# A change to a kernel

A Trainium2 kernel in raw Bass. Each change is traced through the code before it is run; then its result is given, and at the end why.

## The inputs

From the reference program:

~~~python
D_MODEL = 1024
BATCH = 1
SEQ = 512
DEPTH = 1
GRID_W = 64
Q_BLOCK = 128
ROPE_THETA = 10000.0
EPS = 1e-6
H_A = 8
QK_NOPE = 64
QK_ROPE = 32
V_DIM_A = 64
Q_LORA = 256
KV_LORA = 128
H_B = 8
KV_B = 2
HD_B = 64
D_FF = 4 * D_MODEL
PLE_DIM = 256
IN_SPLITS = [Q_LORA, KV_LORA + QK_ROPE, H_B * HD_B, KV_B * HD_B, KV_B * HD_B, D_MODEL, D_MODEL]
D_IN = sum(IN_SPLITS)
DEPTH_2 = 2
N_A_LAYERS = DEPTH_2 // 2
N_B_LAYERS = DEPTH_2 - N_A_LAYERS
GDN_HEADS = 8
GDN_DK = 128
GDN_DV = 128
GDN_QK_WIDTH = GDN_HEADS * GDN_DK
GDN_V_WIDTH = GDN_HEADS * GDN_DV
GDN_CONV = 4
GDN_CHUNK = 64
GDN_IN_WIDTH = 2 * GDN_QK_WIDTH + 2 * GDN_V_WIDTH + 2 * GDN_HEADS
FOX_HEADS = 16
FOX_HD = 64
FOX_WIDTH = FOX_HEADS * FOX_HD
FOX_QBLOCK = 128
KV_WIDTH = 2 * FOX_WIDTH + FOX_HEADS
D_FF_2 = int(math.ceil(8 * D_MODEL / 3 / 256) * 256)
RMS_EPS = 1e-6
_drawn_inputs = setup_inputs
def setup_inputs(seed=0):
    out = dict(first_inputs(seed))
    for name, value in second_inputs(seed + 1).items():
        if name != "x":
            out[name + "_2"] = value
    return out
def setup_inputs(seed=0):
    import zlib
    import numpy as np
    out = dict(_drawn_inputs(seed))
    spreads = {}
    factors = {'g_mix': 4.895, 'g_qa': 8.0, 'g_kva': 5.612, 'g_qn': 8.0, 'g_kn': 8.0, 'g_ple': 25.83}
    for name, (base, spread) in spreads.items():
        noise = np.random.default_rng([zlib.crc32(name.encode()), seed]).standard_normal(out[name].shape)
        drawn = base * np.exp(spread * noise) if base else spread * noise
        out[name] = __import__('jax').numpy.asarray(drawn.astype(out[name].dtype))
    for name, factor in factors.items():
        out[name] = (out[name] * factor).astype(out[name].dtype)
    return out
~~~

## The kernel

This version passes the check below. Parts that the changes do not touch are left out, as marked.

~~~python
import numpy as np
P = 128
T = 512
TT = T // P
D = 1024
DT = D // P
EPS = 1e-6
GRID_W = 64
ROPE_THETA = 10000.0
HEADS = 8
NOPE, ROPE, DV_A = 64, 32, 64
DQ_A = NOPE + ROPE
# ... lines 13 to 50 left out
        at, n = CONST_AT[name]
# ... lines 52 to 73 left out
        at = NOPE + half * (ROPE // 2)
# ... lines 75 to 90 left out
class Stage:
# ... lines 92 to 94 left out
    def sem(self, name):
        s = self.stack.enter_context(self.nc.semaphore(f"{self.label}_{name}"))
        self.sems.append(s)
        return s
    def sbuf(self, name, shape, dtype):
        return self.stack.enter_context(self.nc.sbuf_tensor(f"{self.label}_{name}", shape, dtype))
# ... lines 101 to 114 left out
class Weights:
# ... lines 116 to 141 left out
    def load(self, sp, chunk, item, i):
        kt, cols, source, _ = item
        if chunk.first >= 2:
            sp.wait_ge(self.low_ready, chunk.number - 1)
        sp.dma_start(self.raw[:, chunk.slot, 0:kt * cols].rearrange("p (k c) -> p k c", k=kt),
                     source(i)).then_inc(self.loaded[chunk.slot], 16)
# ... lines 148 to 159 left out
    def shifted(items, by):
        def later(source):
            return lambda i: source(i + by)
        return [(kt, cols, later(source), count) for kt, cols, source, count in items]
    def after_two(self, segments):
        rest, head, need = [], [], 2
# ... lines 166 to 183 left out
        at = names.index(name)
# ... lines 185 to 204 left out
        at = self.tiles_before[chunk.first + by]
# ... lines 206 to 233 left out
def weight_plan(w):
    import concourse.bass as bass
    def cols(matrix, kt, n, at, tiles=2):
        view = matrix.rearrange("(k p) c -> p k c", p=P)
        return (kt, n, lambda i: view[:, :, bass.ds(at(i), n)], tiles)
    def rows(matrix, at):
        view = matrix.rearrange("(k p) c -> p k c", p=P)
        return (2, D, lambda i: view[:, bass.ds(at(i), 2), :], DT)
    def halves(matrix, n, at, half):
        view = matrix.rearrange("(k p) c -> p k c", p=P)
        return (4, n, lambda i: view[:, 4 * half:4 * half + 4, bass.ds(at(i), n)], TT)
# ... lines 245 to 253 left out
    def d1(t0, step):
        return rows(down, lambda i: i * (2 * step) + 2 * t0)
    def swiglu(layer):
# ... lines 257 to 261 left out
        def d(t0, step):
            return rows(outer, lambda i: i * (2 * step) + 2 * t0)
        return [once(g(0, 0), u(0, 0)), (5, [g(1, 2), u(1, 2), d(0, 2), g(2, 2), u(2, 2), d(1, 2)]), once(d(10, 0))]
    gdn, kv = w["gdn_w_in_2"][0], w["w_kv_2"]
    return [
# ... lines 267 to 271 left out
        ("latent_up", [once(cols(qb, 2, HEADS * DQ_A, lambda i: 0, HEADS), cols(kvb, 1, D, lambda i: 0, HEADS + TT))]),
# ... lines 273 to 287 left out
def build_program(nc, w, constants, tables, out, stop=None):
# ... lines 289 to 293 left out
    ds = bass.ds
# ... lines 295 to 308 left out
    with ctx:
# ... lines 310 to 327 left out
        with stage("init") as s:
            rows_in = s.sbuf("gain_rows", [P, P], f32)
            x_rows = s.sbuf("x_rows", [P, TT, D], f32)
            loaded, gains_in, x_in = s.sem("const_loaded"), s.sem("gains_loaded"), s.sem("x_loaded")
            zeroed, turned, copied = s.sem("gain_rows_zeroed"), s.sem("turned"), s.sem("copied")
# ... lines 333 to 381 left out
        class Norm:
            def __init__(self, s, source, tiles, gain_at, split=None, plain=None, add_to=None, given=False,
                         sum_next=False):
                self.source, self.tiles, self.gain_at, self.split = source, tiles, gain_at, split
# ... lines 386 to 390 left out
                (self.squared, self.accumulated, self.summed, self.mean, self.root, self.rstd, self.spread,
                 self.scaled, self.high_done, self.low_even, self.low_odd, self.added) = [s.sem("norm_" + n) for n in (
# ... lines 393 to 397 left out
            def square(self, act, n, source, t):
# ... lines 399 to 403 left out
                nc.scalar.activation(target, source[:, t, :], ACT.Square).then_inc(self.squared, 1)
# ... lines 405 to 413 left out
            def scalar(self, act):
                if not self.given:
                    for t in range(self.tiles):
                        self.square(act, t, self.source, t)
# ... lines 418 to 441 left out
            def vector(self, dve):
# ... lines 443 to 452 left out
                for t in range(tiles + 2):
                    if t < tiles:
# ... lines 455 to 460 left out
                        nc.vector.scalar_tensor_tensor(out=target, in0=self.source[:, t, :], scalar=self.gain_at(t),
# ... lines 462 to 492 left out
        def linear(label, turns, act_in, finish_scalar=None, finish_vector=None, norm=None):
            start = weights.start[label]
            tiles0 = weights.tiles_before[start]
            with stage(label) as s:
                norm = norm and norm(s)
                scalar_done, bank_free = s.sem("scalar_done"), s.sem("bank_free")
                both = finish_scalar is not None and finish_vector is not None
                handed = s.sbuf("handed", [P, 2, T], f32) if both else None
                with nc.Block() as block:
# ... lines 502 to 510 left out
                    def _(pe):
                        if norm is not None:
                            norm.tensor(pe)
                        with pe.Fori(0, turns) as i:
                            for c in range(2):
# ... lines 516 to 518 left out
                                for j in (2 * c, 2 * c + 1):
                                    pe.wait_ge(bank_free, i * 4 + (j + 1))
                                    sl = slice((j % 2) * P, (j % 2 + 1) * P)
# ... lines 522 to 555 left out
        def block_one():
# ... lines 557 to 561 left out
            with attn:
                def keep(name, shape, dtype=f32):
                    return attn.enter_context(nc.sbuf_tensor(name, shape, dtype))
                q_a = keep("q_a", [P, HEADS, T])
                k_a = keep("k_a", [P, HEADS, T])
                v_a = keep("v_a", [P, TT, HEADS * DV_A])
# ... lines 568 to 583 left out
                attention("attn_a", HEADS // 2, split, 0, q_a, k_a, v_a, DQ_A, DV_A, "latent")
                attention("attn_b", HEADS // 2, split, HEADS // 2, qk_b, qk_b, v_b, HD_B, HD_B, "grouped")
            drain_check("attn", lambda sp: sp.dma_start(
                out[0].rearrange("(p a) (c t) -> p (a c) t", a=4, c=2), split[:, 0, :, :].bitcast(f32)))
            with nc.sbuf_tensor("merged", [P, 2, DT, T], f32r) as merged:
                merge(split, gates, merged)
                def add_to_x(bank, _, tile):
                    return nc.vector.tensor_tensor(out=x[:, ds(tile, 1), :], in0=psum[:, bank:bank + 1, :],
                                                   in1=x[:, ds(tile, 1), :], op=ALU.add)
# ... lines 593 to 602 left out
        def mixer_in(norm, split, gates, q_lat, kv_lat, qk_b, v_b, k_pe):
            start = weights.start["mixer_in"]
            last_gate = 2 * DT
            with stage("mixer_in") as s:
                norm = norm(s)
                gate_bank_free, bank_free = s.sem("gate_bank_free"), s.sem("bank_free")
                lower, upper = slice(0, HD_B), slice(HD_B, P)
                whole = slice(0, P)
# ... lines 611 to 613 left out
                with nc.Block() as block:
# ... lines 615 to 622 left out
                    def _(pe):
                        norm.tensor(pe)
                        with pe.Fori(0, 4) as i:
                            for c in range(2):
# ... lines 627 to 629 left out
                                for j in (2 * c, 2 * c + 1):
                                    pe.wait_ge(gate_bank_free, i * 4 + (j + 1))
                                    sl = slice((j % 2) * P, (j % 2 + 1) * P)
# ... lines 633 to 669 left out
                    def _(act):
                        norm.scalar(act)
                        act.sem_inc(gate_bank_free, 4)
                        with act.Fori(0, 4) as i:
                            for c in range(2):
                                weights.split_high(act, Chunk(start + c + 1, i, 2))
                                for j in (2 * c, 2 * c + 1):
                                    act.wait_ge(weights.products, i * 4 + (j + 1))
                                    nc.scalar.activation(gates[:, ds(i * 4 + j, 1), :], psum[:, j:j + 1, :], ACT.Tanh,
# ... lines 679 to 682 left out
                    def _(dve):
                        norm.vector(dve)
                        for n, target in enumerate(targets):
                            dve.wait_ge(weights.products, last_gate + n + 1)
                            for to, rows in target:
                                source = psum[rows, 4 + n % 4, :]
                                if n == 7:
                                    source = source.rearrange("p (j c) -> p j c", j=TT)
                                last = nc.vector.tensor_copy(to, source)
                            last.then_inc(bank_free, 1)
        def latent_up(q_split, kv_split, q_a, k_a, v_a):
            start = weights.start["latent_up"]
            tiles0 = weights.tiles_before[start]
            with stage("latent_up") as s:
                bank_free = s.sem("bank_free")
                with nc.Block() as block:
# ... lines 699 to 709 left out
                    def _(pe):
# ... lines 711 to 713 left out
                        for h in range(HEADS):
# ... lines 715 to 724 left out
                        latent = (kv_split[:, 0, 0, :], kv_split[:, 1, 0, :])
                        for h in range(HEADS):
                            pe.wait_ge(bank_free, tile - 3)
                            at = h * (NOPE + DV_A)
                            last = product(psum[:, tile % 4, :], [y[:, 0, at:at + P] for y in parts],
                                           latent, True, True)
                            last.then_inc(weights.products, 1)
                            tile += 1
                        for j in range(TT):
                            pe.wait_ge(bank_free, tile - 3)
                            last = product(psum[:, tile % 4, :].rearrange("p (h c) -> p h c", h=HEADS),
                                           [y[:, j * P:(j + 1) * P] for y in latent],
                                           [y[:, 0, :].rearrange("p (h c) -> p h c", h=HEADS)[:, :, NOPE:NOPE + DV_A]
# ... lines 738 to 741 left out
                    def _(dve):
                        tile = 0
                        for target, rows in ((q_a, DQ_A), (k_a, NOPE)):
                            for h in range(HEADS):
                                dve.wait_ge(weights.products, tiles0 + tile + 1)
                                nc.vector.tensor_copy(target[0:rows, h, :], psum[0:rows, tile % 4, :]).then_inc(bank_free, 1)
# ... lines 748 to 752 left out
        def rope_and_norms(q_a, k_a, k_pe, qk_b):
            with stage("rope") as s:
# ... lines 755 to 758 left out
                table_in, squared, summed, mean, root, rstd = [s.sem(n) for n in (
                    "table_in", "squared", "summed", "mean", "root", "rstd")]
                spread, normed, rotated, rotation_read = [s.sem(n) for n in (
                    "spread", "normed", "rotated", "rotation_read")]
                scaled, key_roped, turned_ready = s.sem("scaled"), s.sem("key_roped"), s.sem("turned_ready")
                in_place = s.sem("in_place")
                n_a = HEADS + 1
                jobs = [(q_a[0:DQ_A, h, :], DQ_A, 0, DQ_A ** -0.5) for h in range(HEADS)]
                jobs += [(k_pe[:], P, 0, 1.0)]
                jobs += [(qk_b[:, n, :], P, 2, HD_B ** -0.5 if n < 4 else 1.0) for n in range(6)]
                with nc.Block() as block:
# ... lines 770 to 781 left out
                    def _(pe):
# ... lines 783 to 789 left out
                        def rotate_tile(n):
                            tile, rows, _, _ = jobs[n]
                            if n >= 2:
                                pe.wait_ge(rotation_read, n - 1)
                            nc.tensor.matmul(psum[0:rows, 1 + n % 2, :], rotate[0:rows, 0:rows], tile,
# ... lines 795 to 812 left out
                    def _(dve):
# ... lines 814 to 819 left out
                        def rope_tile(n):
                            tile, rows, at, scale = jobs[n]
                            buffer = turned[0:rows, n % 2, :]
# ... lines 823 to 825 left out
                            nc.vector.scalar_tensor_tensor(out=buffer, in0=psum[0:rows, 1 + n % 2, :], scalar=scale,
                                                           in1=table[0:rows, at + 1, :], op0=ALU.mult,
                                                           op1=ALU.mult).then_inc(rotation_read, 1)
                            nc.vector.scalar_tensor_tensor(out=tile, in0=tile, scalar=scale, in1=table[0:rows, at, :],
# ... lines 830 to 833 left out
                        for n in range(HEADS + 1):
                            rope_tile(n)
                        for n in range(6):
                            dve.wait_ge(spread, n + 1)
                            tile = qk_b[:, n, :]
                            nc.vector.scalar_tensor_tensor(out=tile, in0=tile, scalar=gain("g_qn" if n < 4 else "g_kn"),
                                                           in1=psum[:, 3 + n % 2, :], op0=ALU.mult,
                                                           op1=ALU.mult).then_inc(normed, 1)
                        for n in range(n_a, n_a + 6):
                            rope_tile(n)
                    @block.gpsimd
                    def _(pool):
                        pool.wait_ge(in_place, n_a)
                        for h in range(HEADS):
                            nc.gpsimd.tensor_copy(k_a[NOPE:DQ_A, h, :], k_pe[NOPE:DQ_A, :])
        class Pair:
            def __init__(self, first, i=None):
                self.first, self.i, self.parity = first, i, first % 2
            def count(self, each, plus=0):
                if self.i is None:
                    return self.first * each + plus
                return self.i * (2 * each) + (self.first * each + plus)
            def following(self):
                return Pair(self.first + 1, self.i)
            def previous(self):
                return Pair(self.first - 1, self.i)
            def is_first(self):
# ... lines 861 to 872 stand in the diff
                small = s.sbuf("small", [P, 3, units], f32)
                diagonal = square_sum[:].rearrange("p (n c) -> p n c", n=4)
                names = ["q_staged", "v_staged", "scored", "max_ready", "exp_ready", "sum_inverted",
# ... lines 876 to 881 stand in the diff
                    c_col = s.sbuf("c_col", [P, 2, TT, 2], f32)
                    minus_c = s.sbuf("minus_c", [P, 2, T], f32)
                    decayed = s.sbuf("decayed", [P, 4, T], f32)
                    score_read, picked_ready, column_ready, decay_spread, decay_ready = [s.sem(n) for n in (
                        "score_read", "picked_ready", "column_ready", "decay_spread", "decay_ready")]
                def all_pairs(engine, pair):
                    pair(Pair(0), False)
                    with engine.Fori(0, (pairs - 2) // 2) as i:
                        pair(Pair(1, i), False)
                        pair(Pair(2, i), False)
# ... lines 892 to 916 stand in the diff
                                        pool.wait_ge(decay_spread, p.previous().count(2, head + 1))
                                    own = identity[0:FOX_HEADS, ds(p.count(2, head), 1)].broadcast_to([FOX_HEADS, T])
                                    nc.gpsimd.tensor_tensor(out=picked[:, head, :], in0=rows_[:], in1=own,
                                                            op=ALU.mult).then_inc(picked_ready, 1)
                                    if head == 0:
                                        if not p.is_first():
                                            pool.wait_ge(score_read, p.previous().count(units, 1))
                                        nc.gpsimd.tensor_copy(c_col[:, p.parity], cols_[:, :, ds(p.count(2), 2)]
                                                              ).then_inc(column_ready, 1)
                            if not p.is_first():
                                pool.wait_ge(attended, p.previous().count(2, 1))
                            if kind == "grouped":
                                at = p.count(1) // 2 * width_v
                                nc.gpsimd.tensor_copy(v_st[:, p.parity, :, 0:width_v], v[:, :, ds(at, width_v)]
# ... lines 931 to 943 stand in the diff
                                                  key(p, head, keys(qt)), start=True, stop=not forget)
                            if forget:
                                mm = nc.tensor.matmul(psum[:, u % 4, qt * P:(qt + 1) * P], identity,
                                                      constant("causal_bias"), start=False, stop=True)
                            mm.then_inc(scored, 1)
                        def spread(p, head):
                            pe.wait_ge(picked_ready, p.count(2, head + 1))
                            if not p.is_first() or head:
                                pe.wait_ge(decay_ready, p.count(2, head))
                            nc.tensor.matmul(psum[:, 7, :], ones[0:FOX_HEADS].broadcast_to([FOX_HEADS, P]),
                                             picked[:, head, :], start=True, stop=True).then_inc(decay_spread, 1)
                        def turn(p, u):
                            head, qt = divmod(u, TT)
                            pe.wait_ge(prob_ready, p.count(units, u + 1))
                            if not p.is_first() or u >= 2:
                                pe.wait_ge(turned_read, p.count(units, u - 1))
                            for kt in range(keys(qt) // P):
                                target, source = psum[:, 4 + u % 2, kt * P:(kt + 1) * P], prob[:, u % 4, kt * P:(kt + 1) * P]
                                if forget:
                                    mm = nc.tensor.matmul(target, source, diagonal[:, u % 4, :], start=True, stop=True)
                                else:
                                    mm = nc.tensor.transpose(target, source, identity)
                            mm.then_inc(turned, 1)
                        def attend(p, head):
# ... lines 968 to 972 left out
                            for kt in range(TT):
                                at = kt * P if forget else 0
                                v_at = 0 if kind == "grouped" else head * width_v
                                mm = nc.tensor.matmul(psum[head * width_v:(head + 1) * width_v, 6, at:T],
                                                      v_st[:, p.parity, kt, v_at:v_at + width_v], prob_t[:, head, kt, at:T],
                                                      start=(kt == 0), stop=(kt == TT - 1))
                            mm.then_inc(attended, 1)
                        def pair_of(p, last):
                            if p.is_first():
                                if forget:
# ... lines 983 to 985 left out
                            for u in range(units):
                                if u + ahead < units:
                                    score(p, u + ahead)
                                elif not last:
                                    score(p.following(), u + ahead - units)
                                turn(p, u)
                                if u == 1:
                                    if not p.is_first():
                                        attend(p.previous(), 1)
                                    if forget:
# ... lines 996 to 998 left out
                                if u == TT + 1 and forget and not last:
# ... lines 1000 to 1004 left out
                    def _(dve):
                        def normalize(p, u):
# ... lines 1007 to 1009 left out
                            if forget:
                                if not p.is_first() or u >= 4:
                                    dve.wait_ge(turned, p.count(units, u - 3))
                                target, source = diagonal[:, u % 4, :], identity
                            else:
                                target = source = prob[:, u % 4, :]
                            nc.vector.tensor_scalar(target, source, small[:, 2, u:u + 1], None,
                                                    ALU.mult).then_inc(prob_ready, 1)
                        def finish(p):
                            dve.wait_ge(high_ready, p.count(1, 1))
                            at = ds(p.count(1, out_base), 1)
# ... lines 1021 to 1023 left out
                        def pair_of(p, last):
                            for u in range(units):
                                head, qt = divmod(u, TT)
                                dve.wait_ge(scored, p.count(units, u + 1))
                                source = psum[:, u % 4, 0:keys(qt)]
                                if forget:
                                    if u == 0:
                                        dve.wait_ge(column_ready, p.count(1, 1))
                                    if qt == 0:
                                        dve.wait_ge(decay_ready, p.count(2, head + 1))
                                    nc.vector.scalar_tensor_tensor(out=decayed[:, u % 4, 0:keys(qt)], in0=source,
                                                                   scalar=c_col[:, p.parity, qt, head:head + 1],
                                                                   in1=minus_c[:, head, 0:keys(qt)], op0=ALU.add,
                                                                   op1=ALU.add).then_inc(score_read, 1)
                                    dve.wait_ge(score_read, p.count(units, u + 1))
                                    source = decayed[:, u % 4, 0:keys(qt)]
                                nc.vector.tensor_reduce(small[:, 0, u:u + 1], source, AX.X, ALU.max,
# ... lines 1041 to 1043 left out
                                elif not p.is_first():
# ... lines 1045 to 1052 left out
                    def _(act):
                        def read_turned(p, u):
                            head, qt = divmod(u, TT)
                            n = keys(qt) // P
                            act.wait_ge(turned, p.count(units, u + 1))
                            if qt == 0 and not p.is_first():
                                act.wait_ge(attended, p.previous().count(2, head + 1))
                            nc.scalar.copy(prob_t[:, head, 0:n, qt * P:(qt + 1) * P],
# ... lines 1061 to 1068 left out
                        def finish(p):
                            act.wait_ge(attended, p.count(2, 2))
                            nc.scalar.copy(out_split[:, 0, ds(p.count(1, out_base), 1), :],
                                           psum[:, 6:7, :]).then_inc(high_ready, 1)
                        def pair_of(p, last):
                            if p.is_first() and forget:
                                copy_decay(p, 0)
                            for u in range(units):
                                head, qt = divmod(u, TT)
# ... lines 1078 to 1080 left out
                                source = decayed[:, u % 4, 0:keys(qt)] if forget else psum[:, u % 4, :]
                                e = nc.scalar.activation(prob[:, u % 4, 0:keys(qt)], source, ACT.Exp,
# ... lines 1083 to 1086 left out
                                elif not p.is_first():
                                    read_turned(p.previous(), units - 1)
                                if u == 2 and forget:
# ... lines 1090 to 1092 left out
                                if u == 6 and forget and not last:
# ... lines 1094 to 1098 left out
        def merge(attended, gates, merged):
            start = weights.start["merge"]
            tiles0 = weights.tiles_before[start]
            with stage("merge") as s:
                part = s.sbuf("part", [P, 2, 4, T], f32)
                product_read, summed, high_ready = s.sem("product_read"), s.sem("summed"), s.sem("high_ready")
                parts_ready, low_done = s.sem("parts_ready"), s.sem("low_done")
                with nc.Block() as block:
# ... lines 1107 to 1113 left out
                    def _(pe):
                        with pe.Fori(0, 2) as i:
                            for c in range(2):
# ... lines 1117 to 1119 left out
                                for m in range(4):
                                    pe.wait_ge(product_read, i * 8 + 1)
                                    sl = slice(m * P, (m + 1) * P)
# ... lines 1123 to 1128 left out
                    def _(act):
                        act.sem_inc(high_ready, 1)
                        with act.Fori(0, 2) as i:
                            for c in range(2):
                                weights.split_high(act, Chunk(start + c + 1, i, 2))
                            for m in range(4):
                                act.wait_ge(summed, i * 4 + (m + 1))
                                nc.scalar.activation(merged[:, 0, ds(i * 4 + m, 1), :], part[:, 0, m:m + 1, :], ACT.Copy,
                                                     scale=0.5).then_inc(high_ready, 1)
                    @block.vector
                    def _(dve):
                        dve.sem_inc(product_read, 1)
                        dve.sem_inc(low_done, 1)
                        with dve.Fori(0, 2) as i:
                            for c in range(2):
                                for m in range(4):
# ... lines 1145 to 1148 left out
                                    nc.vector.scalar_tensor_tensor(out=part[:, c, m:m + 1, :],
                                                                   in0=gates[:, ds(i * 4 + (DT * c + m), 1), :], scalar=1.0,
# ... lines 1151 to 1156 left out
                            for m in range(4):
                                dve.wait_ge(high_ready, i * 4 + (m + 2))
                                nc.vector.scalar_tensor_tensor(out=merged[:, 1, ds(i * 4 + m, 1), :], in0=part[:, 0, m:m + 1, :],
                                                               scalar=0.5, in1=merged[:, 0, ds(i * 4 + m, 1), :].bitcast(f32),
                                                               op0=ALU.mult, op1=ALU.subtract).then_inc(low_done, 1)
        def mlp(norm, split):
# ... lines 1163 to 1165 left out
            with stage("mlp") as s:
# ... lines 1167 to 1170 left out
                rectified, squared, high_ready, hidden_ready, added = [s.sem(n) for n in (
                    "rectified", "squared", "high_ready", "hidden_ready", "added")]
                with nc.Block() as block:
# ... lines 1174 to 1181 left out
                    def _(pe):
                        norm.tensor(pe)
                        def up(chunk, t, parity):
                            pe.wait_ge(weights.low_ready, chunk.number + 1)
                            high, low = weights.parts(chunk, DT)
                            for m in range(2):
                                if not isinstance(t, int) or t >= 1:
                                    pe.wait_ge(rectified, t * 2 + (m - 1))
                                sl = slice(m * P, (m + 1) * P)
# ... lines 1191 to 1196 left out
                        def down(chunk, t, parity):
# ... lines 1198 to 1200 left out
                            for m in range(DT):
                                if not isinstance(t, int) or t * DT + m >= 4:
                                    pe.wait_ge(added, t * DT + (m - 3))
                                sl = slice(m * P, (m + 1) * P)
                                for k in range(2):
                                    last = product(psum[:, 4 + m % 4, :], (high[:, k, sl], low[:, k, sl]),
                                                   (hidden[:, parity, 0, k, :], hidden[:, parity, 1, k, :]),
# ... lines 1208 to 1218 left out
                    def _(act):
                        norm.scalar(act)
                        def high(t, parity):
# ... lines 1222 to 1227 left out
                            for m in range(2):
                                act.wait_ge(squared, t * 2 + (m + 1))
                                nc.scalar.copy(hidden[:, parity, 0, m, :], square[:, m, :]).then_inc(high_ready, 1)
# ... lines 1231 to 1242 left out
                    def _(dve):
                        norm.vector(dve)
                        def hide(t, parity):
# ... lines 1246 to 1251 left out
                            for m in range(2):
                                dve.wait_ge(high_ready, t * 2 + (m + 1))
                                nc.vector.tensor_tensor(out=hidden[:, parity, 1, m, :], in0=square[:, m, :],
                                                        in1=hidden[:, parity, 0, m, :].bitcast(f32),
# ... lines 1256 to 1271 left out
        def ple(norm, split, scratch):
            start = weights.start["ple"]
            tiles0 = weights.tiles_before[start]
            with stage("ple_in") as s:
                p_rows = s.sbuf("p_rows", [P, TT, 2 * P], f32)
                p_split = s.sbuf("p_split", [P, 2, 2, T], f32r)
                p_in, turned, high_ready = s.sem("p_in"), s.sem("turned"), s.sem("high_ready")
                bank_free = s.sem("bank_free")
                low_ready = s.sem("low_ready")
# ... lines 1281 to 1323 left out
            with stage("ple") as s:
# ... lines 1325 to 1327 left out
                tanh_ready, bank_free, product_ready = s.sem("tanh_ready"), s.sem("bank_free"), s.sem("product_ready")
                with nc.Block() as block:
# ... lines 1330 to 1340 left out
                    def _(pe):
                        norm.tensor(pe)
                        for n in range(4):
                            pe.wait_ge(weights.low_ready, start1 + n + 1)
                            high, low = weights.parts(Chunk(start1 + n), DT)
                            for m in range(2):
# ... lines 1347 to 1349 left out
                                sl = slice(m * P, (m + 1) * P)
# ... lines 1351 to 1379 left out
        def swiglu(label, norm, split, total):
# ... lines 1381 to 1383 left out
            with stage(label) as s:
# ... lines 1385 to 1389 left out
                tanh_ready, gated_ready, inner_ready, high_ready, hidden_ready, added = [s.sem(n) for n in (
# ... lines 1391 to 1397 left out
                with nc.Block() as block:
# ... lines 1399 to 1406 left out
                    def _(pe):
                        norm.tensor(pe)
                        def into_hidden(chunk, t, bank, read):
                            pe.wait_ge(weights.low_ready, chunk.number + 1)
                            high, low = weights.parts(chunk, DT)
                            for m in range(2):
                                if not first(t):
                                    pe.wait_ge(read, t * 2 + (m - 1))
                                sl = slice(m * P, (m + 1) * P)
# ... lines 1416 to 1421 left out
                        def down(chunk, t, parity):
# ... lines 1423 to 1425 left out
                            for m in range(DT):
                                pe.wait_ge(added, t * DT + (m + 5))
                                sl = slice(m * P, (m + 1) * P)
                                for k in range(2):
                                    last = product(psum[:, 4 + m % 4, :], (high[:, k, sl], low[:, k, sl]),
                                                   (hidden[:, parity, 0, k, :], hidden[:, parity, 1, k, :]),
# ... lines 1432 to 1443 left out
                    def _(act):
# ... lines 1445 to 1451 left out
                        def high(t, parity):
                            for m in range(2):
                                act.wait_ge(inner_ready, t * 2 + (m + 1))
                                nc.scalar.copy(hidden[:, parity, 0, m, :], inner[:, m, :]).then_inc(high_ready, 1)
# ... lines 1456 to 1469 left out
                    def _(dve):
                        norm.vector(dve)
                        def hide(t, parity):
# ... lines 1473 to 1487 left out
                            for m in range(2):
                                dve.wait_ge(high_ready, t * 2 + (m + 1))
                                nc.vector.tensor_tensor(out=hidden[:, parity, 1, m, :], in0=inner[:, m, :],
                                                        in1=hidden[:, parity, 0, m, :].bitcast(f32),
# ... lines 1492 to 1507 left out
        def copy_to(target, scale=None):
            def finish(bank, _, tile):
                if scale is None:
                    return nc.vector.tensor_copy(target[:, ds(tile, 1), :], psum[:, bank:bank + 1, :])
                return nc.vector.tensor_scalar(target[:, ds(tile, 1), :], psum[:, bank:bank + 1, :], scale, None, ALU.mult)
            return finish
        def gdn_in(norm, split, qkv, z2, conv, ba):
# ... lines 1515 to 1518 left out
            with stage("gdn_in") as s:
# ... lines 1520 to 1522 left out
                bank_free, tap_done, convolved, tanh_ready, activated = [s.sem(n) for n in (
                    "bank_free", "tap_done", "convolved", "tanh_ready", "activated")]
                z_tanh, z_ready = s.sem("z_tanh"), s.sem("z_ready")
                with nc.Block() as block:
# ... lines 1527 to 1534 left out
                    def _(pe):
                        norm.tensor(pe)
                        def turn(i, first_chunk, free, base):
                            for c in range(2):
# ... lines 1539 to 1541 left out
                                for j in (2 * c, 2 * c + 1):
                                    pe.wait_ge(free, i * 4 + (j + 1))
                                    sl = slice((j % 2) * P, (j % 2 + 1) * P)
# ... lines 1545 to 1562 left out
                    def _(act):
                        norm.scalar(act)
                        act.sem_inc(z_ready, 4)
                        with act.Fori(0, 6) as i:
                            for c in range(2):
                                weights.split_high(act, Chunk(start + c + 1, i, 2))
                                for j in (2 * c, 2 * c + 1):
                                    act.wait_ge(weights.products, i * 4 + (tiles0 + j + 1))
                                    act.wait_ge(activated, i * 4 + (j + 1))
                                    nc.scalar.activation(mixed[:, j % 2, :], psum[:, j, :], ACT.Copy,
                                                         scale=conv[:, ds(i * 4 + (j + 3 * 3 * GH), 1)]).then_inc(tap_done, 1)
# ... lines 1574 to 1587 left out
                    def _(dve):
# ... lines 1589 to 1591 left out
                        with dve.Fori(0, 6) as i:
                            for j in range(4):
                                dve.wait_ge(tap_done, i * 4 + (j + 1))
                                for tap in (2, 1, 0):
# ... lines 1596 to 1598 left out
                                    nc.vector.scalar_tensor_tensor(
                                        out=mixed[:, j % 2, back:T], in0=psum[:, j, 0:T - back],
                                        scalar=conv[:, ds(i * 4 + (j + tap * 3 * GH), 1)],
                                        in1=mixed[:, j % 2, back:T], op0=ALU.mult, op1=ALU.add).then_inc(bank_free if tap == 0 else convolved, 1)
                                dve.wait_ge(tanh_ready, i * 4 + (j + 1))
                                nc.vector.scalar_tensor_tensor(out=qkv[:, ds(i * 4 + j, 1), :], in0=tanh[:, j % 2:j % 2 + 1, :],
                                                               scalar=1.0, in1=mixed[:, j % 2:j % 2 + 1, :], op0=ALU.add,
                                                               op1=ALU.mult).then_inc(activated, 1)
                        with dve.Fori(0, 2) as i:
                            for j in range(4):
                                dve.wait_ge(z_tanh, i * 4 + (j + 1))
                                nc.vector.scalar_tensor_tensor(out=z2[:, ds(i * 4 + j, 1), :], in0=tanh[:, j % 2:j % 2 + 1, :],
# ... lines 1611 to 1615 left out
        def gdn_rows(qkv, ba, rows, columns):
            with stage("gdn_rows") as s:
# ... lines 1618 to 1620 left out
                loaded, squared, summed, act_done, dve_done = [s.sem(n) for n in (
                    "loaded", "squared", "summed", "act_done", "dve_done")]
                zeroed = s.sem("zeroed")
                turned, factors_ready, spread, scaled = [s.sem(n) for n in ("turned", "factors_ready", "spread", "scaled")]
                b_raw, a_raw = ba[:, 0, :], ba[:, 1, :]
                y, size, e, sp, q_mean, k_mean, decay, one = [work[:, n, :] for n in range(8)]
                big_g = rows[0:GH, 3, :]
                def by_chunk(row, n):
                    return row[:, n * P:(n + 1) * P]
                with nc.Block() as block:
# ... lines 1631 to 1635 left out
                    def _(pe):
# ... lines 1637 to 1648 left out
                        for n in range(2 * GH):
# ... lines 1650 to 1652 left out
                            nc.tensor.matmul(psum[:, 3 + n % 4, :], identity[:, n % GH:n % GH + 1].broadcast_to([P, P]),
                                             rows[:, n // GH, :], start=True, stop=True).then_inc(spread, 1)
# ... lines 1655 to 1677 left out
                    def _(dve):
                        dve.wait_ge(loaded, 32)
                        nc.vector.memset(one, 1.0)
                        nc.vector.memset(rows[:], 0.0).then_inc(zeroed, 1)
# ... lines 1682 to 1706 left out
                        nc.vector.reciprocal(rows[0:GH, 2, :], sp).then_inc(dve_done, 1)
                        dve.wait_ge(dve_done, 9)
                        nc.vector.tensor_scalar(y, rows[0:GH, 2, :], 0.5, None, ALU.mult).then_inc(dve_done, 1)
# ... lines 1710 to 1713 left out
                        nc.vector.reciprocal(rows[0:GH, 0, :], q_mean).then_inc(dve_done, 1)
                        nc.vector.reciprocal(rows[0:GH, 1, :], k_mean).then_inc(dve_done, 1)
                        dve.wait_ge(dve_done, 13)
                        nc.vector.tensor_scalar(rows[0:GH, 0, :], rows[0:GH, 0, :], 0.5 * P ** -0.5, None,
                                                ALU.mult).then_inc(factors_ready, 1)
                        dve.wait_ge(dve_done, 14)
                        nc.vector.tensor_scalar(rows[0:GH, 1, :], rows[0:GH, 1, :], 0.5, None, ALU.mult).then_inc(factors_ready, 1)
# ... lines 1721 to 1727 left out
        def gdn_chunks(qkv, rows, columns):
            H = GH
            with stage("gdn_chunks") as s:
# ... lines 1731 to 1745 left out
                S = {n: s.sem(n) for n in names}
                def pair(n):
                    return psum[:, 2 * n:2 * n + 2, :].rearrange("p b (h c) -> p (b h) c", h=4)
                A, B, C, E = [pair(n) for n in range(4)]
                half = (slice(0, H // 2), slice(H // 2, H))
# ... lines 1751 to 1756 left out
                with nc.Block() as block:
# ... lines 1758 to 1827 left out
                    def _(dve):
# ... lines 1829 to 1832 left out
                        with dve.Fori(0, TT) as i:
                            nc.vector.tensor_copy(cols[:].unsqueeze(1), columns[:, ds(i, 1), :, :]).then_inc(S["cols_in"], 1)
# ... lines 1835 to 1938 left out
        def gdn_post(qkv, z2, split):
            with stage("gdn_post") as s:
# ... lines 1941 to 1945 left out
                squared, summed, mean, root, ready, spread, normed_ready, gated_ready, high_ready, low_done = [s.sem(n) for n in (
# ... lines 1947 to 1995 left out
        def fox_kv(norm, split, keys, values, f_raw):
            start = weights.start["fox_kv"]
            tiles0 = weights.tiles_before[start]
            with stage("fox_kv") as s:
                norm = norm(s)
                key_bank_free, value_bank_free = s.sem("key_bank_free"), s.sem("value_bank_free")
                with nc.Block() as block:
# ... lines 2003 to 2055 left out
                    def _(dve):
# ... lines 2057 to 2059 left out
                        with dve.Fori(0, 2) as i:
                            for j in range(4):
                                dve.wait_ge(weights.products, i * 4 + (tiles0 + j + 1))
                                nc.vector.tensor_copy(keys[:, ds(i * 4 + j, 1), :], psum[:, j:j + 1, :]).then_inc(key_bank_free, 1)
                        with dve.Fori(0, 2) as i:
                            for j in range(TT):
                                dve.wait_ge(weights.products, i * 8 + (tiles0 + 8 + 4 + j + 1))
                                nc.vector.tensor_copy(values[:, j, ds(i * T, T)], psum[:, 4 + j, :]).then_inc(value_bank_free, 1)
                        dve.wait_ge(weights.products, tiles0 + 8 + 16 + 1)
                        nc.vector.tensor_copy(f_raw[:], psum[64:64 + FOX_HEADS, 0, :])
        def fox_rows(f_raw, c_rows, c_cols):
            with stage("fox_rows") as s:
# ... lines 2072 to 2074 left out
                loaded, step, exp_ready, ln_ready, turned = [s.sem(n) for n in ("loaded", "step", "exp_ready", "ln_ready", "turned")]
# ... lines 2076 to 2109 left out
        def block_two():
            with ExitStack() as gdn:
# ... lines 2112 to 2115 left out
                rows = keep("gdn_rows_kept", [P, 4, T])
                columns = keep("gdn_columns", [P, TT, 3, GH])
                with ExitStack() as early:
                    conv = early.enter_context(nc.sbuf_tensor("conv", [P, N_CONV], f32))
                    ba = early.enter_context(nc.sbuf_tensor("gdn_ba", [GH, 2, T], f32))
                    with stage("conv") as s:
                        conv_rows = s.sbuf("conv_rows", [N_CONV, P], f32)
                        loaded, turned = s.sem("loaded"), s.sem("turned")
# ... lines 2124 to 2180 left out
        def write_out():
            with stage("write") as s:
                rows_out = s.sbuf("rows", [P, TT, D], f32)
                turned, copied, stored = s.sem("turned"), s.sem("copied"), s.sem("stored")
# ... lines 2185 to 2234 left out
~~~

## The check

Each version is built for the chip and then run in the instruction-level simulator with its race detector on. The run must end, and the outputs must be finite and agree with the reference within bounds. A version can fail by a data race, a semaphore race, a deadlock, NaN or inf, wrong values, a read of memory that it has not written, or a refusal by the build. The simulator fills memory that was never written with NaN and refuses most reads of bytes that still belong to an earlier tile. The race detector takes semaphore waits and drains, with what follows from them, as order. Queue order serves between TensorE's matmuls and transposes, except in the row-tile case below; on another engine it does not order a compute instruction's write after an earlier compute instruction's read, whatever the distance. It also counts as data races, when nothing orders them, two engines on one PSUM bank and 32-partition quadrant, reads included; two matmuls from different row tiles of one tiling mode into one bank and quadrant; and two Pool instructions in which different Q7 cores both read or both write the same 16 partitions, the cores being counted from each operand's start partition. A wait on an engine's compute instruction covers its earlier compute instructions. Most reads of SBUF or PSUM bytes last written under another tensor's name are refused, padding included.

## Change 1, to the kernel above

~~~diff
--- before.py
+++ after.py
@@ -861,12 +861,10 @@
                 return self.i is None and self.first == 0
         def attention(label, pairs, out_split, out_base, q, k, v, rows, width_v, kind, decay=None):
             latent, forget = kind == "latent", kind == "forget"
-            heads_on = 2 if latent else 1
             units = 2 * TT
             ahead = 3
             with stage(label) as s:
-                q_st = s.sbuf("q_st", [P, 2, heads_on, T], f32)
-                k_st = None if latent else s.sbuf("k_st", [P, 2, T], f32)
+                q_st = s.sbuf("q_st", [P, 2, 2, T], f32)
                 v_st = s.sbuf("v_st", [P, 2, TT, P], f32)
                 prob = s.sbuf("prob", [P, 4, T], f32)
                 prob_t = s.sbuf("prob_t", [P, 2, TT, T], f32)
@@ -876,6 +874,7 @@
                          "prob_ready", "turned", "turned_read", "attended", "high_ready", "stored"]
                 (q_staged, v_staged, scored, max_ready, exp_ready, sum_inverted,
                  prob_ready, turned, turned_read, attended, high_ready, stored) = [s.sem(n) for n in names]
+                q_zeroed = s.sem("q_zeroed")
                 if forget:
                     rows_, cols_ = decay
                     picked = s.sbuf("picked", [FOX_HEADS, 2, T], f32)
@@ -892,25 +891,31 @@
                     pair(Pair(pairs - 1), True)
                 def keys(qt):
                     return (qt + 1) * P if forget else T
+                contracted = rows if latent else P
                 def query(pair, head, qt):
-                    if latent:
-                        return q_st[0:rows, pair.parity, head, qt * P:(qt + 1) * P]
-                    return q_st[head * rows:(head + 1) * rows, pair.parity, 0, qt * P:(qt + 1) * P]
+                    return q_st[0:contracted, pair.parity, head, qt * P:(qt + 1) * P]
                 def key(pair, head, n):
                     if latent:
-                        return k[0:rows, ds(pair.count(2, head), 1), 0:n]
-                    return k_st[head * rows:(head + 1) * rows, pair.parity:pair.parity + 1, 0:n]
+                        tile = pair.count(2, head)
+                    elif forget:
+                        tile = pair.count(1)
+                    else:
+                        tile = pair.count(1) // 2 + HEADS // 2
+                    return k[0:contracted, ds(tile, 1), 0:n]
                 with nc.Block() as block:
                     @block.gpsimd
                     def _(pool):
                         def pair_of(p, _):
                             if not p.is_first():
                                 pool.wait_ge(scored, p.previous().count(units, 1))
-                            source = q[0:rows, ds(p.count(2), 2), :] if latent else q[:, ds(p.count(1), 1), :]
-                            if not latent:
-                                tile = p.count(1) if forget else p.count(1) // 2 + HEADS // 2
-                                nc.gpsimd.tensor_copy(k_st[:, p.parity:p.parity + 1, :], k[:, ds(tile, 1), :])
-                            nc.gpsimd.tensor_copy(q_st[0:rows if latent else P, p.parity], source).then_inc(q_staged, 1)
+                            if latent:
+                                nc.gpsimd.tensor_copy(q_st[0:rows, p.parity], q[0:rows, ds(p.count(2), 2), :]).then_inc(q_staged, 2)
+                            else:
+                                for head in range(2):
+                                    at = slice(head * rows, (head + 1) * rows)
+                                    nc.gpsimd.tensor_copy(q_st[at, p.parity, head:head + 1, :],
+                                                          q[at, ds(p.count(1), 1), :]).then_inc(q_staged, 1)
+                                    pool.wait_ge(q_staged, p.count(2, head + 1))
                             if forget:
                                 for head in range(2):
                                     if not p.is_first():
@@ -931,13 +936,16 @@
                                                       ).then_inc(v_staged, 1)
                             else:
                                 nc.gpsimd.tensor_copy(v_st[:, p.parity], v[:, :, ds(p.count(P), P)]).then_inc(v_staged, 1)
+                        if not latent:
+                            nc.gpsimd.memset(q_st[:], 0.0).then_inc(q_zeroed, 1)
+                            pool.wait_ge(q_zeroed, 1)
                         all_pairs(pool, pair_of)
                     @block.tensor
                     def _(pe):
                         def score(p, u):
                             head, qt = divmod(u, TT)
                             if u == 0:
-                                pe.wait_ge(q_staged, p.count(1, 1))
+                                pe.wait_ge(q_staged, p.count(2, 2))
                             if not p.is_first() or u >= 4:
                                 pe.wait_ge(score_read if forget else exp_ready, p.count(units, u - 3))
                             mm = nc.tensor.matmul(psum[:, u % 4:u % 4 + 1, 0:keys(qt)], query(p, head, qt),
~~~

### Trace

1. Hunks in order.
 - Hunk 1: drops `heads_on` and `k_st`; `q_st` becomes `[P, 2, 2, T]` for every kind.
 - Hunk 2: adds the semaphore `q_zeroed`.
 - Hunk 3: `contracted` is `rows` for latent, else `P`; `query` takes partitions 0:contracted of the head's own slot; `key` reads `k` directly with a computed tile.
 - Hunk 3, Pool part: latent staging increments `q_staged` by 2; the other kinds copy two 64-partition halves, one increment each, each followed by a Pool wait. The `k_st` copy goes.
 - Hunk 4: a Pool memset of `q_st` with `q_zeroed`, non-latent only; PE waits `q_staged` at `p.count(2, 2)`.

2. Space. Non-latent formerly held q_st 2·1·512·4 = 4096 B plus k_st 4096 B per partition, 8192 B in all. Now q_st is 2·2·512·4 = 8192 B. Latent already had that size. Growth is zero bytes.

3. Do the scores keep their value? Head 0 uses `q_st[0:128, parity, 0]`: partitions 0-63 hold q's lower half and 64-127 hold memset zeros. Head 1 uses slot 1, with zeros below and q's upper half above. The product over 128 partitions is the old 64-row sum plus zeros times the other half of k. The old copy took all P partitions of the same k tile and both halves were used by one head or the other, so both halves are written, ordinary key data. The zero half is never overwritten: copies go only to `at` of slot `head`, for either parity. The values hold.

4. Is the key tile right? Grouped: `pair.count(1) // 2 + HEADS // 2`, pairs 0,1,2,3 give tiles 4,4,5,5, within the six tiles of qk_b (`range(6)` in rope). Forget: tile p. Both match the removed Pool lines. The form `Pair(3, i)` from `following()` in the loop gives i·2 + 3; with 4 pairs the loop runs once, i = 0, so 3 // 2 + 4 = 5, in range. With 8 fox pairs i reaches 2, and `Pair(3, 2).count(1)` is 7, the last pair. The same expression formerly indexed k on Pool; PE already used a run-time `ds` on k for latent.

5. Operand shapes. The moving operand is [128, 1, n] against output `psum[:, u % 4:u % 4 + 1, 0:keys(qt)]`, [128, 1, n]; n is at most 512, one bank. Stationary is [128, 128]. The attention buffers and qk_b are f32 (`keep(..., dtype=f32)`). The fox keys' allocation is in left-out lines, so its dtype is not printed. Both heads now occupy the whole row range, so the 64-row tile positions disappear and no pair of row tiles meets in one bank.

6. Who writes the zeros before the first read? `nc.gpsimd.memset(q_st[:], 0.0).then_inc(q_zeroed, 1)`, then `pool.wait_ge(q_zeroed, 1)`, then the copies. PE reads after `q_staged` reaches 2, incremented by copies issued only after the wait on the memset. The chain memset, wait, copy, wait orders PE after the zeros. Closed.

7. Do the Q7 cores conflict? The Trainium skill says consecutive Pool instructions are not a barrier between cores. The check counts cores from the start partition, so the head 1 copy at partition 64 runs cores 0-3 on partitions 64-127, where the memset and the v_st copies use cores 4-7.
 - Against the memset: the q_zeroed wait stands between.
 - Against the previous pair's v_st, c_col and picked instructions: `pool.wait_ge(q_staged, p.count(2, head + 1))` after head 0 waits for 2p + 1, and a wait on a compute instruction covers earlier compute instructions of that engine.
 - Against this pair's later copies, starting at partition 0: the wait after head 1 needs 2p + 2.
 Reads of q at 64-127 are covered by the same waits. No unordered pair remains.

8. Counts of q_staged. Non-latent: pair 0 gives 1 then 2; `Pair(1, 0)` waits 3 and 4; for fox the last pair, 7, waits 15 and 16. Each value is met by one copy, and Pool cannot issue the next increment before its wait passes. PE waits 2p + 2: 2, 4, up to 16. Latent: +2 per pair, PE waits 2, 4, 6, 8. Counts agree, and Pool's self-waits depend only on its own finished copies, so they cannot cycle.

9. Is `.then_inc(q_staged, 2)` on a Pool copy legal? The Trainium skill's overview lists compute semaphores as incrementing by 1, beside 16 for DMA. The printed engine instructions all use 1; `act.sem_inc(gate_bank_free, 4)` raises by 4 but is a separate semaphore instruction. The printed code shows `then_inc` taking a value argument, and no printed line or message shows the builder rejecting 2. The doubt stays as a build risk that the page cannot settle.

10. Write after read on q_st. Pair p writes parity p % 2, last read by pair p − 2. The Pool wait is `scored` at 8(p − 1) + 1, the first score of pair p − 1. PE issues all eight scores of p − 2 earlier, and the skill states that MATMULs complete in program order, so those reads are done. For pair 2, `scored` ≥ 9 means units 0-7 of pair 0 are finished. Both new copies follow this wait. Closed.

11. The removed k_st copy. Its protection was against overwriting a staging buffer; k itself has no printed writer inside attention. The rope stage writes qk_b before attention opens, in an earlier stage with its own block. Pool writes into q_st and v_st do not touch k. PE therefore reads a fixed tensor.

12. Weighing. Values, tiles, zeroing order, core overlap, reuse and counts all close. The riskiest new access is the head 1 copy at partitions 64-127, run by cores 0-3; the q_zeroed wait and the q_staged waits close it. What remains is the increment of 2 on a compute instruction, a possible refusal but not a demonstrated one. The forecast is that the version should pass.

Verdict before the run: it passes the check (chance of passing: 83 in 100).

### Result

The version passed the check.

## Why change 1 passed

A near version failed with a data race:

~~~text
RaceCondition: Serialization hazard (Pool instruction with Q7 core 0 reading SBUF partitions 64-79 then Pool instruction with Q7 core 4 reading SBUF partitions 64-79): the earlier instruction is Pool instruction #47 and engine Pool is only synchronized with Pool instructions through #45 when the current instruction issues; two Q7 cores both reading, or both writing, the same 16 SBUF partitions at the same time can corrupt data and hang the Pool engine (seen on trn2 hardware). Make the Pool engine wait for the earlier instruction's completion before it issues the current one.
Earlier instruction:
[cut]
~~~

From that version to this one:

~~~diff
--- before.py
+++ after.py
@@ -916,4 +916,5 @@
                                     nc.gpsimd.tensor_copy(q_st[at, p.parity, head:head + 1, :],
                                                           q[at, ds(p.count(1), 1), :]).then_inc(q_staged, 1)
+                                    pool.wait_ge(q_staged, p.count(2, head + 1))
                             if forget:
                                 for head in range(2):
~~~

The riskiest new access is the head 1 copy. Its operands start at partition 64, so cores 0-3 serve partitions 64-127. `memset(q_st[:], 0.0)` and the `v_st` copy start at partition 0 and use cores 4-7 there. The check's rule, repeated in the message, refuses two Pool instructions in which different Q7 cores both read or both write the same 16 partitions unless a wait or an explicit drain orders them. The GPSIMD page also says consecutive Pool instructions are no barrier between cores.

`pool.wait_ge(q_zeroed, 1)` separates the memset. `pool.wait_ge(q_staged, p.count(2, head + 1))` separates the rest: after head 0 it waits for 2p + 1, so the previous pair's `v_st` copy is complete before head 1. After head 1 it waits for 2p + 2, before this pair's copies from partition 0.

The near version lacks only that line. Its message has core 0 reading partitions 64-79, which fits the head 1 copy of `q[at, ...]`, then core 4 reading the same, an instruction starting at partition 0: likely the `v_st` copy of `v`. Pool was synchronized only through #45, the earlier instruction being #47. The chip effect of that race was not run here; the message reports such hazards seen on trn2.

The trace in hindsight. Step 7 decided it: it places cores 0-3 on partitions 64-127 for the head 1 copy and names the two `q_staged` waits, the very line the near version lacks. 

The result settles step 9's doubt as far as the build and the simulator go: `.then_inc(q_staged, 2)` on a Pool copy is accepted. It settles nothing about that increment on a chip, where the Trainium skill's overview gives 1 for compute semaphores.

The eight fox pairs in steps 4 and 8, and step 11's claim that rope comes before attention, rest on left-out calls. Step 5 says itself that the dtype of the fox keys is not printed.

To carry over. When a Pool copy is split into halves that start at different partitions, count its Q7 cores from each operand's start. Then find the wait that separates it from every neighbouring Pool instruction, before and after, including the previous trip's, that reads or writes those partitions from another start.
